# Start of the convolution layer: second-half squares shared between GpSimd and Vector, matmuls on constants added, a square-sum matmul moved

A Trainium2 kernel in raw Bass, reviewed for correctness before it was run.

## The reference

~~~python
import math
import jax, jax.numpy as jnp
from jax import lax
import numpy as np
D_MODEL = 1024
BATCH = 1
SEQ = 1024
DEPTH = 2
N_MIXERS = 2
N_CONV = (DEPTH + 1) // 2
N_ATTN = DEPTH // 2
CONV_WIDTH = 3
HEAD_DIM = 64
N_HEADS = D_MODEL // HEAD_DIM
Q_BLOCK = 128
RMS_EPS = 1e-6
kernel_name = "hybrid_shortconv_forgetting_attention"
def _rmsnorm(x, g):
    xf = x.astype(jnp.float32)
    inv = lax.rsqrt(jnp.mean(xf * xf, axis=-1, keepdims=True) + RMS_EPS)
    return (xf * inv * g.astype(jnp.float32)).astype(x.dtype)
def _short_conv_layer(x, norm_g, w_in, conv_w, w_out):
    h = _rmsnorm(x, norm_g)
    proj = jnp.einsum('bsd,de->bse', h, w_in)
    b_g, c_g, xin, z = jnp.split(proj, 4, axis=-1)
    u = c_g * xin
    y = lax.conv_general_dilated(
        u, conv_w[:, None, :].astype(u.dtype),
        window_strides=(1,), padding=[(CONV_WIDTH - 1, 0)],
        dimension_numbers=('NWC', 'WIO', 'NWC'),
        feature_group_count=D_MODEL)
    y = b_g * y * jax.nn.silu(z)
    return x + jnp.einsum('bse,ed->bsd', y, w_out)
def _forgetting_attention(q, k, v, log_f):
    S = q.shape[2]
    c = jnp.cumsum(log_f, axis=-1)
    scale = 1.0 / math.sqrt(HEAD_DIM)
    kpos = jnp.arange(S)
    neg = jnp.finfo(jnp.float32).min
    def block(i):
        start = i * Q_BLOCK
        qb = lax.dynamic_slice_in_dim(q, start, Q_BLOCK, axis=2)
        cb = lax.dynamic_slice_in_dim(c, start, Q_BLOCK, axis=2)
        s = jnp.einsum('bhqd,bhkd->bhqk', qb, k) * scale
        s = s + cb[..., :, None] - c[..., None, :]
        qpos = start + jnp.arange(Q_BLOCK)
        s = jnp.where(kpos[None, :] <= qpos[:, None], s, neg)
        p = jax.nn.softmax(s, axis=-1)
        return jnp.einsum('bhqk,bhkd->bhqd', p, v)
    out = lax.map(block, jnp.arange(S // Q_BLOCK))
    nb, b, h, qn, dh = out.shape
    return jnp.transpose(out, (1, 2, 0, 3, 4)).reshape(b, h, nb * qn, dh)
def _attn_layer(x, norm_g, w_in, b_f, q_g, k_g, w_out):
    B, S, D = x.shape
    h = _rmsnorm(x, norm_g)
    proj = jnp.einsum('bsd,de->bse', h, w_in)
    q = proj[..., 0 * D:1 * D]
    k = proj[..., 1 * D:2 * D]
    v = proj[..., 2 * D:3 * D]
    z = proj[..., 3 * D:4 * D]
    f_logit = proj[..., 4 * D:].astype(jnp.float32) + b_f.astype(jnp.float32)
    to_heads = lambda t: jnp.transpose(t.reshape(B, S, N_HEADS, HEAD_DIM), (0, 2, 1, 3))
    q = _rmsnorm(to_heads(q), q_g).astype(jnp.float32)
    k = _rmsnorm(to_heads(k), k_g).astype(jnp.float32)
    v = to_heads(v).astype(jnp.float32)
    log_f = jnp.transpose(jax.nn.log_sigmoid(f_logit), (0, 2, 1))
    o = _forgetting_attention(q, k, v, log_f)
    o = jnp.transpose(o, (0, 2, 1, 3)).reshape(B, S, D).astype(x.dtype)
    o = o * jax.nn.silu(z)
    return x + jnp.einsum('bse,ed->bsd', o, w_out)
def setup_inputs(seed: int = 0) -> dict:
    key = jax.random.key(seed)
    ks = jax.random.split(key, 12)
    D = D_MODEL
    s_d = D ** -0.5
    x = jax.random.normal(ks[0], (BATCH, SEQ, D), jnp.float32)
    conv_norm_g = 1.0 + 0.02 * jax.random.normal(ks[1], (N_CONV, D), jnp.float32)
    conv_w_in = jax.random.normal(ks[2], (N_CONV, D, 4 * D), jnp.float32) * s_d
    conv_w = jax.random.normal(ks[3], (N_CONV, CONV_WIDTH, D), jnp.float32) * (CONV_WIDTH ** -0.5)
    conv_w_out = jax.random.normal(ks[4], (N_CONV, D, D), jnp.float32) * s_d
    attn_norm_g = 1.0 + 0.02 * jax.random.normal(ks[5], (N_ATTN, D), jnp.float32)
    attn_w_in = jax.random.normal(ks[6], (N_ATTN, D, 4 * D + N_HEADS), jnp.float32) * s_d
    attn_b_f = jax.random.uniform(ks[7], (N_ATTN, N_HEADS), jnp.float32, 1.0, 4.0)
    attn_q_norm_g = 1.0 + 0.02 * jax.random.normal(ks[8], (N_ATTN, HEAD_DIM), jnp.float32)
    attn_k_norm_g = 1.0 + 0.02 * jax.random.normal(ks[9], (N_ATTN, HEAD_DIM), jnp.float32)
    attn_w_out = jax.random.normal(ks[10], (N_ATTN, D, D), jnp.float32) * s_d
    return {"x": x, "conv_norm_g": conv_norm_g, "conv_w_in": conv_w_in, "conv_w": conv_w,
            "conv_w_out": conv_w_out, "attn_norm_g": attn_norm_g, "attn_w_in": attn_w_in,
            "attn_b_f": attn_b_f, "attn_q_norm_g": attn_q_norm_g, "attn_k_norm_g": attn_k_norm_g,
            "attn_w_out": attn_w_out}
def reference(x, conv_norm_g, conv_w_in, conv_w, conv_w_out, attn_norm_g, attn_w_in,
              attn_b_f, attn_q_norm_g, attn_k_norm_g, attn_w_out):
    for i in range(DEPTH):
        j = i // N_MIXERS
        if i % N_MIXERS == 0:
            x = _short_conv_layer(x, conv_norm_g[j], conv_w_in[j], conv_w[j], conv_w_out[j])
        else:
            x = _attn_layer(x, attn_norm_g[j], attn_w_in[j], attn_b_f[j],
                            attn_q_norm_g[j], attn_k_norm_g[j], attn_w_out[j])
    return x
_drawn_inputs = setup_inputs
def setup_inputs(seed=0):
    import zlib
    import numpy as np
    out = dict(_drawn_inputs(seed))
    spreads = {}
    factors = {'attn_norm_g': 7.692, 'attn_q_norm_g': 8.0, 'attn_k_norm_g': 8.0}
    for name, (base, spread) in spreads.items():
        noise = np.random.default_rng([zlib.crc32(name.encode()), seed]).standard_normal(out[name].shape)
        drawn = base * np.exp(spread * noise) if base else spread * noise
        out[name] = __import__('jax').numpy.asarray(drawn.astype(out[name].dtype))
    for name, factor in factors.items():
        out[name] = (out[name] * factor).astype(out[name].dtype)
    return out
~~~

## The kernel before

This version passed the check below.

Parts that the change does not touch are left out, as marked.

~~~python
import concourse.bass as bass
from concourse import mybir
from contextlib import ExitStack
F32 = mybir.dt.float32
F32R = mybir.dt.float32r
BF16 = mybir.dt.bfloat16
ALU = mybir.AluOpType
ACT = mybir.ActivationFunctionType
AX = mybir.AxisListType
P = 128
D = 1024
S = 1024
KT = D // P
KH = KT // 2
NH = 16
DH = D // NH
PAIRS = NH // 2
HALF = S // 2
TAPS = 3
EPS = 1e-6
MASKED = -3.0e38
N_FORGET, N_AIN, N_AOUT = 0, 1, 4 * KT + 1
N_TILES = 5 * KT + 1
CONV_COLUMNS = [1, 2, 3, 0]
ATTN_COLUMNS = [0, 1, 3, 2]
B_PROJ, B_SCORE, B_PT, B_OUT, B_MISC = 0, 2, 4, 6, 7
PRODUCTS = 7
Q, G, E, F = 0, 1, 2, 3
BANK = (Q, G, E, Q, F, E, F)
OPENS = (True, True, True, False, True, False, False)
PER_STEP = 2 * PRODUCTS
CONV_STEPS = KT
RING = 5
ORDER = [0, 4, 1, 5, 2, 6, 3, 7]
BANKS = (0, 4, 1, 5, 2, 6, 3, 7)
B12_SLOT = 6
Y_SLOT = 3
STEPS = [(x, t) for x in range(2) for t in (3, 2, 1, 0)]
CHUNK0 = [0, 4, 7, 9, 10, 14, 17, 19]
CHUNKS = 20
# ... lines 41 to 44 left out
AHEAD = 4
BY_VECTOR, BY_GPSIMD = [0, 1, 2, 3, 6], [4, 5]
PER_AHEAD = KT - 1
AHEAD_PIECES = ([(u, k) for u in range(2) for k in range(KH)]
# ... lines 49 to 53 left out
def entry(sp, p, e):
    return ENTRIES0 + PER_STEP * (sp - 1) + 2 * p + e
OUT0 = entry(CONV_STEPS, 0, 0)
def out_entry(m, kh):
    return OUT0 + 2 * m + kh
ENTRIES = out_entry(KT, 0)
def group(sp, e):
    return 2 * (sp - 1) + e + 1
def hybrid(nc, x, w_cin, w_cout, w_ain, w_forget, w_aout, conv_gain, conv_taps, attn_gain, b_forget,
           q_gain, k_gain, out):
    x1_dram = nc.dram_tensor("x1_dram", [P, KT, S], F32, kind="Internal").ap()
    c_dram = nc.dram_tensor("c_dram", [NH, 4, S], F32, kind="Internal").ap()
    with ExitStack() as ctx:
        def sb(name, shape, dt=F32, where=ctx):
            return where.enter_context(nc.sbuf_tensor(name, shape, dt))
        def sem(name):
            return ctx.enter_context(nc.semaphore(name))
        ps = ctx.enter_context(nc.psum_tensor("ps", [P, 8, HALF], F32))
# ... lines 72 to 74 left out
        mean_d = sb("mean_d", [P, P])
        mean_h = sb("mean_h", [P, P], F32R)
        g1 = sb("g1", [P, KT])
        g1n = sb("g1n", [P, KT])
# ... lines 79 to 89 left out
        for b in range(PRODUCTS):
            if b == 3:
                start_ctx = ExitStack()
                x_sq = sb("x_sq", [P, 2 * KT, HALF], where=start_ctx)
                start_ctx.close()
            if b == 2:
# ... lines 96 to 143 left out
        forget_ctx = ExitStack()
        wf = sb("wf", [P, KT, 3 * NH], F32R, where=forget_ctx)
        wf_raw = sb("wf_raw", [P, KT, NH], where=forget_ctx)
        forget_ctx.close()
        w_raw = sb("w_raw", [P, 2, KT, P])
        w_hi0 = sb("w_hi0", [P, KT, P], F32R)
        w_lo0 = sb("w_lo0", [P, KT, P], F32R)
        osum = sb("osum", [P, HALF])
        sq_hi = sb("sq_hi", [P, HALF], F32R)
        y0 = sb("y0", [P, HALF])
        p_small = sb("p_small", [P, 2, 3 * P * 2])
        h_lo1 = sb("h_lo1", [P, KH, S], F32R)
        sb("ubuf_end", [P, 8])
        w_hi, w_lo = (w_hi0, w_hi1), (w_lo0, w_lo1)
        def hh(k):
            return h_hi[:, k, :]
        def hl(k):
            return (h_lo0, h_lo1)[k // KH][:, k % KH, :]
        s_const = sem("const_landed")
        s_ident = sem("identity_made")
        s_vconst = sem("constants_made")
        s_g1 = sem("conv_gain_landed")
        s_g1n = sem("conv_gain_scaled")
        s_x = [sem(f"x_landed{i}") for i in range(KT)]
        s_w0 = [sem(f"first_weights_landed{i}") for i in range(ENTRIES0)]
        s_raw = [sem(f"raw_landed{i}") for i in range(2)]
        s_rawo = [sem(f"out_weights_landed{i}") for i in range(2)]
        s_s = sem("weight_sums")
        s_ahi = sem("a_hi_made")
        s_alo = sem("a_lo_made")
        s_sqm = sem("squares_made")
        s_sqp2 = sem("squares_paired")
        s_sqa = sem("squares_summed")
        s_xln = sem("x_rsqrt_guessed")
        s_hn = [sem(f"block_normed{b}") for b in range(4)]
        s_t2 = [sem(f"block_summed{b}") for b in range(4)]
        s_bhi = [sem(f"b_hi_made{b}") for b in range(PRODUCTS)]
        s_blo = [sem(f"b_lo_made{b}") for b in range(PRODUCTS)]
        s_prod = sem("entries_used")
        s_q3 = sem("first_halves_done")
        s_ev = sem("first_step_evacuated")
        s_p0 = sem("p0_read")
        s_u = sem("u_read")
        s_c11 = sem("c11_made")
        s_v = sem("u_plus_p2_made")
        s_c22 = sem("c22_made")
        s_c12 = sem("c12_made")
        s_c21 = sem("c21_made")
        s_gat = sem("gating_steps")
        s_gate = sem("gate_made")
        s_yhi = sem("y_hi_made")
        s_ylo = sem("y_lo_made")
        s_xr = [sem(f"x_reloaded{i}") for i in range(KT)]
        s_co = sem("out_units_done")
        s_x1 = sem("x1_made")
        s_xsq = sem("x1_squares_made")
        s_xsa = sem("x1_squares_added")
        s_hh = sem("h_hi_made")
        s_h = sem("h_ready")
        s_wraw = [sem(f"w_landed{i}") for i in range(2)]
        s_whi = sem("w_hi_made")
        s_wlo = sem("w_lo_made")
        s_unit = sem("units_done")
        s_free = sem("last_reads_of_h")
        s_ms = sem("mean_square_done")
# ... lines 209 to 274 left out
        def entry_source(i):
            if i < ENTRIES0:
                return first_source(i)
            if i >= OUT0:
                m, kh = divmod(i - OUT0, 2)
                return raw[:, 0, m % 2, kh * KH:(kh + 1) * KH, :]
            p, e = divmod((i - ENTRIES0) % PER_STEP, 2)
# ... lines 282 to 294 left out
        GATING = 6
        @block.sync
        def _(sp):
# ... lines 298 to 411 left out
            def load_x1(m):
                if m == 0:
                    sp.wait_ge(s_spill, 16 * KT)
                    sp.wait_ge(s_qhi, 2 * PAIRS)
                    sp.wait_ge(s_stq, 2 * PAIRS)
                elif m == 1:
                    sp.wait_ge(s_khi, 2 * PAIRS)
                    sp.wait_ge(s_stk, 2 * PAIRS)
                elif m < AHEAD + 2:
                    sp.wait_ge(s_pre, 2 * (m - 2) + 2)
                else:
# ... lines 423 to 430 left out
            load_w(w_aout, N_AOUT + KT - 1, (N_AOUT + KT - 1) % 2, KT - 1)
            def store_out(m):
                if m < AHEAD:
                    sp.wait_ge(s_fin, 2 * m + 2)
                else:
                    sp.wait_ge(s_or, 2 * (m - AHEAD) + 2)
                sp.dma_start(out[:, m, :], y2[:, m, :]).then_inc(s_out, 16)
            store_out(AHEAD)
            load_x1(AHEAD + 2)
            for m in range(AHEAD):
                store_out(m)
            store_out(AHEAD + 1)
            load_x1(AHEAD + 3)
            for m in range(AHEAD + 2, KT - 1):
                store_out(m)
            for h in range(2):
                sp.wait_ge(s_or, 2 * (KT - 1 - AHEAD) + h + 1)
                sp.dma_start(out[:, KT - 1, halves(h)], y2[:, KT - 1, halves(h)]).then_inc(s_out, 16)
            sp.wait_ge(s_out, 16 * (KT + 1))
        @block.tensor
        def _(pe):
            mm = nc.tensor.matmul
            def unit_part(slot, bank, h, ks, mov_hi, mov_lo, ready=None, when=None, end=KT - 1):
                last = None
                for at, k in enumerate(ks):
                    if ready is not None:
                        pe.wait_ge(ready, when[k])
                    for st, mov in ((w_hi, mov_hi), (w_hi, mov_lo), (w_lo, mov_hi)):
                        last = mm(ps[:, bank, :], st[slot][:, k, :], mov(k)[:, halves(h)],
                                  start=(at == 0 and (when or k == 0) and st is w_hi and mov is mov_hi),
                                  stop=(k == end and st is w_lo))
                return last
            def square_sum(h, j, n):
                pe.wait_ge(s_sqp2, j + 1 if h == 0 else 4 + 3 * j + 3)
                mm(ps[:, F + 4 * h, :], mean_d[:, :], x_sq[:, h * KT + j * KT // n, :],
                   start=(j == 0), stop=(j == n - 1)).then_inc(s_sqa, 1)
            def three(bank, i, b, k, first, last):
                for st, mov in ((a_hi, b_hi[b]), (a_hi, b_lo[b]), (a_lo, b_hi[b])):
                    ins = mm(ps[:, bank, :], st[:, i % RING, k, :], mov[:, k, :],
                             start=(first and st is a_hi and mov is b_hi[b]),
                             stop=(last and st is a_lo), skip_group_check=True)
                return ins
            pe.wait_ge(s_vconst, 1)
            for j in range(4):
                square_sum(0, j, 4)
            for k in range(KH):
                pe.wait_ge(s_blo[0], k + 1)
                for t in range(4):
                    if k == 0:
                        pe.wait_ge(s_alo, t + 1)
                    three(BANKS[t], t, 0, k, k == 0, False)
                for j in ((), (0, 1), (), ())[k]:
                    square_sum(1, j, 2)
            for t in range(4):
                if t == 2:
                    pe.wait_ge(s_hn[0], KH)
                    pe.wait_ge(s_hn[1], KH)
                if t == 3:
                    pe.wait_ge(s_hn[2], KH)
                    pe.wait_ge(s_hn[3], KH)
                for k in range(KH):
                    pe.wait_ge(s_blo[B12_SLOT], k + 1)
                    last = three(BANKS[4 + t], t, B12_SLOT, k, k == 0, False)
                last.then_inc(s_prod, 1)
            for t in range(4):
                pe.wait_ge(s_alo, 4 + t + 1)
                for k in range(KH):
                    pe.wait_ge(s_blo[1], k + 1)
                    last = three(BANKS[t], 4 + t, 1, k, False, k == KH - 1)
                last.then_inc(s_q3, 1)
            for t in range(4):
                for k in range(KH):
                    pe.wait_ge(s_blo[5], k + 1)
                    last = three(BANKS[4 + t], 4 + t, 5, k, False, k == KH - 1)
                last.then_inc(s_prod, 1)
            for sp in range(1, CONV_STEPS):
                for p in range(PRODUCTS):
                    for e in range(2):
                        n, done = entry(sp, p, e), group(sp, e)
                        pe.wait_ge(s_alo, n + 1)
                        if sp == 1 and p in (0, 1, 2, 4):
                            pe.wait_ge(s_ev, 2 * (0, 1, 2, 4).index(p) + e + 1)
                        if sp > 1 and p == 0:
                            pe.wait_ge(s_u, done - 2)
                        if sp > 1 and p == 1:
# ... lines 516 to 531 left out
            def conv_out(m, h, ks, first, last):
# ... lines 533 to 538 left out
                for k in ks:
# ... lines 540 to 542 left out
                    for st, mov in ((a_hi, b_hi), (a_hi, b_lo), (a_lo, b_hi)):
                        ins = mm(ps[:, BANKS[u % 8], :], st[:, i, k % KH, :], mov[Y_SLOT + s][:, 2 * c + h, :],
                                 start=(first and k == ks[0] and st is a_hi and mov is b_hi),
                                 stop=(last and k == ks[-1] and st is a_lo), skip_group_check=True)
# ... lines 547 to 560 left out
            for h in range(2):
                for k in range(KT):
                    pe.wait_ge(s_h, 2 * k + h + 1)
                    for mov in (hh, hl):
                        last = mm(ps[0:3 * NH, 4 + h, :], wf[:, k, :], mov(k)[:, halves(h)],
                                  start=(k == 0 and mov is hh), stop=(k == KT - 1 and mov is hl))
                last.then_inc(s_unit, 1)
            pe.wait_ge(s_xsa, 2 * KT)
            for h in range(2):
                mm(ps[:, 6 + h, :], mean_d[:, :], acc[:, halves(h)], start=True, stop=True).then_inc(s_ms, 1)
            def scores(it, i, par):
                pair = it - 1
# ... lines 573 to 584 left out
                for c in range(n):
                    bank = B_SCORE + (c if t >= 2 else par)
                    last_c = c == n - 1
                    for a, b in ((q1, k1), (q2, k2)):
                        last = mm(ps[:, bank, 0:w], a[:, side, qs:qs + P],
                                  b[:, side, c * w:(c + 1) * w], start=(a is q1), stop=(a is q2))
                last.then_inc(s_sc, 1)
# ... lines 592 to 610 left out
            def pv(it, i, c):
# ... lines 612 to 620 left out
                for kp in range(2):
                    skip = P if kp and c == t else 0
                    for mov in (pt_hi, pt_lo):
                        last = mm(ps[:, B_OUT, at + skip:at + 2 * P], v_st[:, side, 2 * c + kp, :],
                                  mov[:, g % 2, kp * 2 * P:(kp + 1) * 2 * P - skip],
                                  start=(c == 0 and kp == 0 and mov is pt_hi),
                                  stop=(c == t and kp == 1 and mov is pt_lo))
                last.then_inc(s_pv, 1)
            def head_square(it, u):
# ... lines 630 to 634 left out
                pe.wait_ge(s_sql, 4 * it + u + 1)
                mm(ps[:, B_MISC, :], mean_h[:, :], sq_hi[:, :], start=True, stop=False)
                mm(ps[:, B_MISC, :], mean_h[:, :], sq_lo[:, :], start=False, stop=True).then_inc(s_ssq, 1)
            def transpose_v(side):
                r = DH * side
# ... lines 640 to 644 left out
            def unit_start(it, i):
                if i % 2 == 0:
                    pe.wait_ge(s_wlo, N_AIN + 4 * it + i // 2 + 1)
                if i < 2:
                    if counted(4 * it - 1 + i):
                        pe.wait_ge(s_vz, 4 * it - 1 + i)
                elif i < 6:
                    pe.wait_ge(s_qkraw, 4 * it + i - 1)
                else:
                    pe.wait_ge(s_vz, 4 * it + i - 5)
            def piece(it, i, p):
# ... lines 656 to 658 left out
                if p == KT - 1:
                    last.then_inc(s_unit, 1)
                elif i == 7:
                    last.then_inc(s_free, 1)
            def out_ahead(f):
# ... lines 664 to 679 left out
            def pieces(it, i, proj, ps_):
                for p in ps_:
                    if proj:
                        piece(it, i, p)
                    elif p < PER_AHEAD:
                        out_ahead(PER_AHEAD * i + p)
            def iteration(it, proj, att, before):
# ... lines 687 to 743 left out
            for u in range(2 * AHEAD):
# ... lines 745 to 747 left out
                for st, mov in ((w7_hi, hh), (w7_hi, hl), (w7_lo, hh)):
                    last = mm(ps[:, B_SCORE + u % 4, :], st[:, m, :], mov(KT - 1)[:, halves(h)],
                              start=(st is w7_hi and mov is hh), stop=(st is w7_lo))
                last.then_inc(s_tail, 1)
# ... lines 752 to 761 left out
        def _(act):
            A = nc.scalar.activation
# ... lines 764 to 770 left out
            def squared(c):
                h, k = divmod(c, KT)
                act.wait_ge(s_x[c // 2], 16)
                A(x_sq[:, c, :], xy[:, k, halves(h)], ACT.Square).then_inc(s_sqm, 1)
            def a_high(i):
                if i < ENTRIES0:
                    act.wait_ge(s_w0[i], 16)
                elif i >= OUT0:
                    m = (i - OUT0) // 2
                    act.wait_ge(s_rawo[m % 2], 16 * (m // 2 + 1))
                else:
# ... lines 782 to 785 left out
                    else:
                        act.wait_ge(s_s, 8 * (sp - 1) + (2 * e + p - 1 if p < 4 else 4 + 2 * (p - 4) + e + 1))
                if i - RING >= OUT0:
                    act.wait_ge(s_co, 2 * ((i - RING - OUT0) // 2) + 2)
                elif i >= RING:
                    act.wait_ge(s_prod, i - RING + 1)
                A(a_hi[:, i % RING, :, :], entry_source(i), ACT.Copy).then_inc(s_ahi, 1)
# ... lines 793 to 797 left out
            def b_high(b, k, part=0):
                at = block_at(b, k)
                if b == B12_SLOT and part == 0:
                    act.wait_ge(s_hn[2], k + 1)
                    at = xy[:, k, halves(1)]
                elif b in (2, 3, 4, 6):
                    act.wait_ge(s_t2[(2, 3, 4, 6).index(b)], k + 1)
                else:
# ... lines 806 to 848 left out
            def h_high(u):
                m, h = divmod(u, 2)
                act.wait_ge(s_x1, u + 1)
                if u == 0:
                    act.wait_ge(s_const, 16 * 7)
                    act.wait_ge(s_prod, OUT0)
                A(hh(m)[:, halves(h)], xy[:, m, halves(h)], ACT.Copy, scale=g2[:, m:m + 1]).then_inc(s_hh, 1)
            act.wait_ge(s_vconst, 1)
# ... lines 857 to 1112 left out
                A(h_hi[:, k, cols], y2[:, k, cols], ACT.Copy).then_inc(s_y2h, 1)
            iteration(0, True, False, False)
            iteration(1, True, True, False)
            for it in range(2, PAIRS - 1):
                iteration(it, True, True, True)
            iteration(PAIRS - 1, True, True, True, last=True)
            iteration(PAIRS, False, True, True)
            pt_split(PAIRS, 7, 0)
            out_copy(PAIRS, 7)
            y2_split(KT - 1, 0)
            y2_split(KT - 1, 1)
            w7_copy(AHEAD - 1)
            for n in range(N_AOUT + AHEAD + 1, N_TILES):
                split_w(n, n % 2, n // 2)
        @block.vector
        def _(dve):
            v = nc.vector
            TT, TS, STT = v.tensor_tensor, v.tensor_scalar, v.scalar_tensor_tensor
            steps = [0]
            def own(ins):
                steps[0] += 1
                ins.then_inc(s_dve, 1)
                dve.wait_ge(s_dve, steps[0])
            v.memset(mean_d[:, :], 1.0 / D)
            v.memset(eps_col[:, :], EPS)
            for a in range(2):
                for b in range(2):
                    v.memset(mean_h[a * DH:(a + 1) * DH, b * DH:(b + 1) * DH].bitcast(F32), 1.0 / DH if a == b else 0.0)
            v.memset(mask_bf[:, :], 0.0).then_inc(s_vconst, 1)
            v.memset(ubuf[:, 0:2], 0.0)
            dve.wait_ge(s_g1, 16)
            TS(g1n[:, :], g1[:, :], -0.5, None, ALU.mult).then_inc(s_g1n, 1)
            def add_squares(n, c, step):
                dve.wait_ge(s_sqm, c + step + 1)
                if step == 2:
                    dve.wait_ge(s_sqp2, n)
                TT(x_sq[:, c, :], x_sq[:, c, :], x_sq[:, c + step, :], ALU.add).then_inc(s_sqp2, 1)
            def x_refine(h):
                dve.wait_ge(s_xln, 2 * h + 2)
                own(TT(rs_t[:, h, :], x_g[:, h, :], x_g[:, h, :], ALU.mult))
                own(STT(rs_t[:, h, :], ps[:, F + 4 * h, :], EPS, rs_t[:, h, :], ALU.add, ALU.mult))
                own(STT(ps[:, F + 4 * h, :], rs_t[:, h, :], 3.0, x_g[:, h, :], ALU.subtract, ALU.mult))
            def normed(m, h):
                STT(xy[:, m, halves(h)], xy[:, m, halves(h)], g1n[:, m:m + 1], ps[:, F + 4 * h, :],
                    ALU.mult, ALU.mult).then_inc(s_hn[m // KH + 2 * h if h == 0 else 2 + m // KH], 1)
            def b_low(b, k, part=0):
                dve.wait_ge(s_bhi[b], KH * part + k + 1)
                at = xy[:, k, halves(1)] if b == B12_SLOT and part == 0 else block_at(b, k)
                TT(b_lo[b][:, k, :], at, b_hi[b][:, k, :].bitcast(F32), ALU.subtract).then_inc(s_blo[b], 1)
            def t1(k):
                dve.wait_ge(s_blo[0], k + 1)
                dve.wait_ge(s_hn[2], k + 1)
                TT(xy[:, k, halves(0)], xy[:, k, halves(1)], xy[:, k, halves(0)], ALU.subtract)\
                    .then_inc(s_t2[0], 1)
            def t2(k):
                dve.wait_ge(s_t2[0], k + 1)
                dve.wait_ge(s_blo[2], k + 1)
                dve.wait_ge(s_hn[3], k + 1)
                TT(xy[:, k, halves(0)], xy[:, KH + k, halves(1)], xy[:, k, halves(0)], ALU.subtract)\
                    .then_inc(s_t2[1], 1)
            def t3(k):
                dve.wait_ge(s_t2[0], k + 1)
                dve.wait_ge(s_blo[B12_SLOT], k + 1)
                TT(xy[:, k, halves(1)], xy[:, KH + k, halves(1)], xy[:, k, halves(1)], ALU.subtract)\
                    .then_inc(s_t2[2], 1)
            def t4(k):
                dve.wait_ge(s_t2[1], k + 1)
                dve.wait_ge(s_blo[1], k + 1)
                TT(xy[:, KH + k, halves(0)], xy[:, KH + k, halves(0)], xy[:, k, halves(0)], ALU.subtract)\
                    .then_inc(s_t2[3], 1)
            def sums(sp, e):
# ... lines 1184 to 1187 left out
                a11, a21, a22 = (raw[:, e, t, h * KH:(h + 1) * KH, :] for t, h in ((0, 0), (1, 0), (1, 1)))
                TT(s_t[:, e, 0, :, :], a21, a22, ALU.add).then_inc(s_s, 1)
                dve.wait_ge(s_s, at + 1)
                TT(s_t[:, e, 1, :, :], s_t[:, e, 0, :, :], a11, ALU.subtract).then_inc(s_s, 1)
# ... lines 1192 to 1205 left out
            def c11(sp, e):
                at = group_at(sp, e)[0]
                dve.wait_ge(s_prod, entry(sp, 1, e) + 1)
                dve.wait_ge(s_p0, group(sp, e))
                TT(at, ps[:, 4 * e + G, :], at, ALU.add).then_inc(s_c11, 1)
            def u_p2(sp, e):
                _, _, u, at = group_at(sp, e)
                dve.wait_ge(s_prod, entry(sp, 2, e) + 1)
                dve.wait_ge(s_u, group(sp, e))
                TT(at, ps[:, 4 * e + E, :], u, ALU.add).then_inc(s_v, 1)
            def c22(sp, e):
                at = group_at(sp, e)[3]
                dve.wait_ge(s_prod, entry(sp, 4, e) + 1)
                dve.wait_ge(s_v, group(sp, e))
                TT(at, ps[:, 4 * e + F, :], at, ALU.add).then_inc(s_c22, 1)
            def c12(sp, e):
                _, at, u, _ = group_at(sp, e)
                dve.wait_ge(s_prod, entry(sp, 5, e) + 1)
                TT(at, ps[:, 4 * e + E, :], u, ALU.add).then_inc(s_c12, 1)
            def c21(sp, e):
                at = group_at(sp, e)[2]
                dve.wait_ge(s_prod, entry(sp, 6, e) + 1)
                dve.wait_ge(s_c12, group(sp, e))
                TT(at, ps[:, 4 * e + F, :], at, ALU.add).then_inc(s_c21, 1)
            def conv(sp):
                j, at = ORDER[sp], GATING * sp
# ... lines 1232 to 1237 left out
                for i in range(TAPS):
                    w = taps[:, TAPS - 1 - i, j:j + 1]
                    us = ubuf[:, 2 - i:2 - i + S]
                    dve.wait_ge(s_gat, at + 1 + i)
                    if i == 0:
                        TS(ca[:, :], us, w, None, ALU.mult).then_inc(s_gat, 1)
                    else:
                        STT(ca[:, :], us, w, ca[:, :], ALU.mult, ALU.add).then_inc(s_gat, 1)
            def gated(sp):
                j, at = ORDER[sp], GATING * sp
                if sp:
                    dve.wait_ge(s_gate, group(sp, 1))
                    dve.wait_ge(s_c21, group(sp, 1))
                else:
                    dve.wait_ge(s_ev, 8)
                dve.wait_ge(s_gat, at + 4)
                TT(ca[:, :], ca[:, :], zbuf[:, :], ALU.mult).then_inc(s_gat, 1)
                dve.wait_ge(s_gat, at + 5)
                TT(xy[:, j, :], xy[:, j, :], ca[:, :], ALU.mult).then_inc(s_gat, 1)
            def y_low(m):
                dve.wait_ge(s_yhi, ORDER.index(m) + 1)
                TT(y_at(b_lo, m), xy[:, m, :].rearrange("p (a n) -> p a n", a=2), y_at(b_hi, m).bitcast(F32),
                   ALU.subtract).then_inc(s_ylo, 1)
            def x1_add(u):
                m, h = divmod(u, 2)
                dve.wait_ge(s_co, u + 1)
                dve.wait_ge(s_xr[m], 16)
                TT(xy[:, m, halves(h)], ps[:, BANKS[u % 8], :], xy[:, m, halves(h)], ALU.add).then_inc(s_x1, 1)
            def h_low(u):
                m, h = divmod(u, 2)
                dve.wait_ge(s_hh, u + 1)
                STT(hl(m)[:, halves(h)], xy[:, m, halves(h)], g2[:, m:m + 1],
                    hh(m)[:, halves(h)].bitcast(F32), ALU.mult, ALU.subtract).then_inc(s_h, 1)
            for n in range(4):
                add_squares(n, 2 * n, 1)
            dve.wait_ge(s_g1n, 1)
            x_refine(0)
            normed(0, 0)
            normed(1, 0)
            add_squares(4, 8, 1)
            b_low(0, 0)
            normed(2, 0)
            add_squares(5, 10, 1)
            b_low(0, 1)
            normed(3, 0)
            add_squares(6, 8, 2)
            b_low(0, 2)
            add_squares(7, 12, 1)
            b_low(0, 3)
            add_squares(8, 14, 1)
            add_squares(9, 12, 2)
            for k in range(KH):
                normed(KH + k, 0)
            x_refine(1)
            normed(0, 1)
            normed(1, 1)
            for k in range(KH):
                b_low(B12_SLOT, k)
                if k < 2:
                    normed(k + 2, 1)
            for k in range(KH):
                normed(KH + k, 1)
            for k in range(KH):
                b_low(1, k)
            for k in range(KH):
                b_low(5, k)
            for k in range(KH):
                t1(k)
            for k in range(KH):
                b_low(2, k)
                t2(k)
                t3(k)
            for k in range(KH):
                b_low(3, k)
                t4(k)
                b_low(4, k)
            dve.wait_ge(s_const, 16 * 7)
            own(TS(gq[:, :], gq[:, :], -0.5 / DH ** 0.5, None, ALU.mult))
            own(TS(gk[:, :], gk[:, :], -0.5, None, ALU.mult))
            sums(1, 0)
            sums(1, 1)
            conv(0)
            gated(0)
            late_sums(1)
# ... lines 1322 to 1360 left out
            own(STT(t, inv[:, :], -0.5, inv[:, :], ALU.mult, ALU.mult))
            own(STT(ms, ms, EPS, t, ALU.add, ALU.mult))
            own(STT(inv[:, :], ms, 1.5, inv[:, :], ALU.add, ALU.mult))
            dve.wait_ge(s_spill, 16 * KT)
            def forget(part):
                f, m0, ones = p_big[0:NH, 0, :], p_big[0:NH, 1, :], y2[0:NH, KT - 1, :]
                if part == 0:
                    dve.wait_ge(s_fc, 1)
                    for h in range(2):
                        ins = TT(f[:, halves(h)], ps[0:NH, 4 + h, :], m0[:, halves(h)], ALU.add)
                    ins.then_inc(s_f, 1)
                    dve.wait_ge(s_f, 1)
                    TT(f, f, inv[0:NH, :], ALU.mult).then_inc(s_f, 1)
                    dve.wait_ge(s_f, 2)
                    TS(f, f, b_f[:, :], None, ALU.add).then_inc(s_f, 1)
                    dve.wait_ge(s_f, 3)
                    TS(m0, f, 0.0, None, ALU.min).then_inc(s_f, 1)
# ... lines 1378 to 1382 left out
                if part == 2:
                    dve.wait_ge(s_clear, 9)
                    dve.wait_ge(s_f, 6)
                    v.tensor_tensor_scan(f, ones, m0, 0.0, ALU.mult, ALU.add).then_inc(s_f, 1)
                if part == 3:
                    dve.wait_ge(s_fa, 3)
# ... lines 1389 to 1391 left out
            def row_max(it, i, par):
# ... lines 1393 to 1398 left out
                own_block = ps[:, bank, end - P:end]
                TT(own_block, own_block, mask_bf[:, 0:P], ALU.add).then_inc(s_mk, 1)
                dve.wait_ge(s_mk, 16 * pair + 2 * i + par + 1)
                if t >= 2:
# ... lines 1403 to 1419 left out
            def out_sum(it, i):
                side, t = STEPS[i]
                r = DH * side
                dve.wait_ge(s_oc, 4 * (it - 1) + 2 * side + (1 if t == 2 else 2))
                TT(osum[r:r + DH, :], ps[0:DH, B_OUT, :], osum[r:r + DH, :], ALU.add).then_inc(s_os, 1)
            def out_gate(it, i):
                pair = it - 1
# ... lines 1427 to 1441 left out
            NEWTON = 3
            def refine(it, u, base, local, between=None):
# ... lines 1444 to 1448 left out
                dve.wait_ge(s_dve, base + local + 1)
                STT(ms, ms, EPS, newton[:, :], ALU.add, ALU.mult).then_inc(s_dve, 1)
                if between:
                    row_max(it, between, 0)
# ... lines 1453 to 1539 left out
            def add_ahead(u):
# ... lines 1541 to 1544 left out
                TT(y2[:, m, halves(h)], ps[:, B_PROJ + h, :], (qn, kn)[m % 2][:, halves(h)],
                   ALU.add).then_inc(s_pre, 1)
            first = steps[0] + iteration(0, True, False, False, steps[0])
            per = iteration(1, True, True, False, first)
# ... lines 1549 to 1560 left out
            def add_out(m, h):
# ... lines 1562 to 1565 left out
                TT(y2[:, m, halves(h)], ps[:, bank, :], (qn, kn)[m % 2][:, halves(h)],
                   ALU.add).then_inc(s_or, 1)
            add_out(AHEAD, 0)
            add_out(AHEAD, 1)
            for u in range(2 * AHEAD):
                m, h = divmod(u, 2)
                dve.wait_ge(s_tail, u + 1)
                dve.wait_ge(s_pre, u + 1)
                TT(y2[:, m, halves(h)], ps[:, B_SCORE + u % 4, :], y2[:, m, halves(h)],
                   ALU.add).then_inc(s_fin, 1)
            for m in range(AHEAD + 1, KT):
                for h in range(2):
                    add_out(m, h)
        @block.gpsimd
        def _(pool):
            g = nc.gpsimd
            TT = g.tensor_tensor
            g.memset(ident[:, :], 0.0).then_inc(s_ident, 1)
            pool.wait_ge(s_ident, 1)
            g.affine_select(out=ident[:, :], in_=ident[:, :], compare_op=ALU.not_equal, fill=1.0, base=0,
                            pattern=[[-1, P]], channel_multiplier=1).then_inc(s_ident, 1)
            pool.wait_ge(s_vconst, 1)
            pool.wait_ge(s_ident, 2)
            g.affine_select(out=mask_bf[:, :], in_=mask_bf[:, :], compare_op=ALU.is_ge, fill=MASKED,
                            base=0, pattern=[[-1, P]], channel_multiplier=1)
            g.tensor_copy(ident_bf[:, :], ident[:, :]).then_inc(s_ident, 1)
            def a_low(i):
                pool.wait_ge(s_ahi, i + 1)
                TT(a_lo[:, i % RING, :, :], entry_source(i), a_hi[:, i % RING, :, :].bitcast(F32),
                   ALU.subtract).then_inc(s_alo, 1)
            def x1_sum(u):
                h = u % 2
                pool.wait_ge(s_xsq, u + 1)
                if u:
                    pool.wait_ge(s_xsa, u)
                TT(acc[:, halves(h)], acc[:, halves(h)], sq2[:, u % 2, :], ALU.add).then_inc(s_xsa, 1)
            for i in range(OUT0):
                a_low(i)
            pool.wait_ge(s_alo, OUT0)
            g.memset(acc[:, :], 0.0).then_inc(s_zero, 1)
            g.memset(wf[:, :, NH:2 * NH].bitcast(F32), 0.0).then_inc(s_wz, 1)
            for i in range(OUT0, OUT0 + RING):
                a_low(i)
            pool.wait_ge(s_zero, 1)
            for m in range(KT):
                after = [i for i in (out_entry(m, 0) + RING, out_entry(m, 1) + RING) if i < ENTRIES]
                if m == 0:
                    for i in after:
                        a_low(i)
                x1_sum(2 * m)
                if m:
                    for i in after:
                        a_low(i)
                x1_sum(2 * m + 1)
                if m == 2:
                    pool.wait_ge(s_whi, N_FORGET + 1)
                    TT(wf[:, :, 2 * NH:3 * NH], wf_raw[:, :, :], wf[:, :, 0:NH].bitcast(F32),
                       ALU.subtract).then_inc(s_wlo, 1)
                if m == 6:
                    pool.wait_ge(s_whi, N_AIN + 1)
                    TT(w_lo[1][:, :, :], w_raw[:, 1, :, :], w_hi[1][:, :, :].bitcast(F32),
                       ALU.subtract).then_inc(s_wlo, 1)
            pool.wait_ge(s_co, 2 * KT)
            pool.wait_ge(s_xsa, 2 * KT)
            cleared = 0
            for rows, value in ((DH, 0.0), (4, 1.0)):
                for side in range(2):
                    r = DH * (1 - side)
                    for st in (q2, k2):
                        if cleared:
                            pool.wait_ge(s_clear, cleared)
                        g.memset(st[r:r + rows, side, :].bitcast(F32), value).then_inc(s_clear, 1)
                        cleared += 1
            pool.wait_ge(s_clear, 8)
            pool.wait_ge(s_spill, 16 * KT)
            g.memset(y2[0:NH, KT - 1, :], 1.0).then_inc(s_clear, 1)
            pool.wait_ge(s_clear, 9)
            def w_low(n, slot):
                pool.wait_ge(s_whi, n + 1)
                TT(w_lo[slot][:, :, :], w_raw[:, slot, :, :], w_hi[slot][:, :, :].bitcast(F32),
                   ALU.subtract).then_inc(s_wlo, 1)
            def normalise(it, i, par):
                pair = it - 1
                w = keys(STEPS[i][1], par)
                col = 2 * (i % 2) + par
                pool.wait_ge(s_rd, 16 * pair + 2 * i + par + 1)
                p = (p_big if i % 2 == 0 else p_small)[:, par, 0:w]
                if w == S:
# ... lines 1654 to 1657 left out
            def square_lo(it, u):
                pool.wait_ge(s_qsq, 4 * it + u + 1)
                TT(sq_lo[:, :], sq_raw[:, :], sq_hi[:, :].bitcast(F32), ALU.subtract)\
                    .then_inc(s_sql, 1)
            def stack_k_lo(pair, side):
                r = DH * side
                pool.wait_ge(s_khi, 2 * pair + side + 1)
                TT(k2[r:r + DH, side, :], kn[r:r + DH, :], k1[r:r + DH, side, :].bitcast(F32),
                   ALU.subtract).then_inc(s_stk, 1)
                pool.wait_ge(s_stk, 2 * pair + side + 1)
            def y2_low(k):
                pool.wait_ge(s_y2h, k + 1)
                TT(hl(k), y2[:, k, :], hh(k).bitcast(F32), ALU.subtract).then_inc(s_y2l, 1)
            def iteration(it, proj, att):
                for i in range(8):
# ... lines 1673 to 1682 left out
                    if att and i == 1 and proj:
                        pool.wait_ge(s_pn, 16 * it - 13)
                        stack_k_lo(it - 1, 1)
                    if not proj and i == 2:
                        pool.wait_ge(s_pn, 16 * it - 11)
                        stack_k_lo(it - 1, 1)
                    if proj and i == 7:
                        if att:
                            pool.wait_ge(s_pn, 16 * it - 1)
                        else:
                            pool.wait_ge(s_wlo, N_AIN + 4 * it + 5)
                        stack_k_lo(it, 0)
                    if att:
# ... lines 1696 to 1707 left out
def kernel(**inputs):
# ... lines 1709 to 1733 left out
    for name, a in laid_out.items():
        a = np.ascontiguousarray(a)
        arrays[f"in_{name}"] = a
        args.append(nc.dram_tensor(f"in_{name}", a.shape, mybir.dt.from_np(a.dtype), kind="ExternalInput").ap())
    args.append(nc.dram_tensor("out", (P, KT, S), F32, kind="ExternalOutput").ap())
# ... lines 1739 to 1742 left out
~~~

## The change

The opening RMS norm needs the squares of x summed over two halves of the sequence. Vector was doing all the pairwise adds between its normalising steps. Most second-half adds now go to GpSimd, between its first low-part subtractions, and Vector keeps only the last two. TensorE runs fifty matmuls on a constant matrix while it waits for the first normalised block, so that its clock stays up. The second of the two second-half square-sum matmuls moves to a later point in the first product, where its inputs should be ready.

~~~diff
--- before.py
+++ after.py
@@ -172,8 +172,10 @@
         s_ahi = sem("a_hi_made")
         s_alo = sem("a_lo_made")
         s_sqm = sem("squares_made")
         s_sqp2 = sem("squares_paired")
+        s_sqg = sem("second_squares_paired_by_gpsimd")
+        s_sqv = sem("second_squares_paired_by_vector")
         s_sqa = sem("squares_summed")
         s_xln = sem("x_rsqrt_guessed")
         s_hn = [sem(f"block_normed{b}") for b in range(4)]
         s_t2 = [sem(f"block_summed{b}") for b in range(4)]
@@ -459,10 +461,18 @@
                         last = mm(ps[:, bank, :], st[slot][:, k, :], mov(k)[:, halves(h)],
                                   start=(at == 0 and (when or k == 0) and st is w_hi and mov is mov_hi),
                                   stop=(k == end and st is w_lo))
                 return last
+            def on_constants(n):
+                for _ in range(n):
+                    mm(ps[:, 1, 0:P], mean_h[:, :], mean_h[:, :], start=True, stop=True)
             def square_sum(h, j, n):
-                pe.wait_ge(s_sqp2, j + 1 if h == 0 else 4 + 3 * j + 3)
+                if h == 0:
+                    pe.wait_ge(s_sqp2, j + 1)
+                elif j == 0:
+                    pe.wait_ge(s_sqg, 3)
+                else:
+                    pe.wait_ge(s_sqv, 2)
                 mm(ps[:, F + 4 * h, :], mean_d[:, :], x_sq[:, h * KT + j * KT // n, :],
                    start=(j == 0), stop=(j == n - 1)).then_inc(s_sqa, 1)
             def three(bank, i, b, k, first, last):
                 for st, mov in ((a_hi, b_hi[b]), (a_hi, b_lo[b]), (a_lo, b_hi[b])):
@@ -472,16 +482,19 @@
                 return ins
             pe.wait_ge(s_vconst, 1)
             for j in range(4):
                 square_sum(0, j, 4)
+            on_constants(50)
             for k in range(KH):
                 pe.wait_ge(s_blo[0], k + 1)
                 for t in range(4):
                     if k == 0:
                         pe.wait_ge(s_alo, t + 1)
                     three(BANKS[t], t, 0, k, k == 0, False)
-                for j in ((), (0, 1), (), ())[k]:
-                    square_sum(1, j, 2)
+                    if (k, t) == (1, 3):
+                        square_sum(1, 0, 2)
+                    if (k, t) == (2, 0):
+                        square_sum(1, 1, 2)
             for t in range(4):
                 if t == 2:
                     pe.wait_ge(s_hn[0], KH)
                     pe.wait_ge(s_hn[1], KH)
@@ -1141,13 +1154,17 @@
             v.memset(mask_bf[:, :], 0.0).then_inc(s_vconst, 1)
             v.memset(ubuf[:, 0:2], 0.0)
             dve.wait_ge(s_g1, 16)
             TS(g1n[:, :], g1[:, :], -0.5, None, ALU.mult).then_inc(s_g1n, 1)
-            def add_squares(n, c, step):
-                dve.wait_ge(s_sqm, c + step + 1)
-                if step == 2:
-                    dve.wait_ge(s_sqp2, n)
-                TT(x_sq[:, c, :], x_sq[:, c, :], x_sq[:, c + step, :], ALU.add).then_inc(s_sqp2, 1)
+            def add_squares(c):
+                dve.wait_ge(s_sqm, c + 2)
+                TT(x_sq[:, c, :], x_sq[:, c, :], x_sq[:, c + 1, :], ALU.add).then_inc(s_sqp2, 1)
+            def add_last_squares():
+                dve.wait_ge(s_sqm, 2 * KT)
+                TT(x_sq[:, 14, :], x_sq[:, 14, :], x_sq[:, 15, :], ALU.add).then_inc(s_sqv, 1)
+                dve.wait_ge(s_sqv, 1)
+                dve.wait_ge(s_sqg, 4)
+                TT(x_sq[:, 12, :], x_sq[:, 12, :], x_sq[:, 14, :], ALU.add).then_inc(s_sqv, 1)
             def x_refine(h):
                 dve.wait_ge(s_xln, 2 * h + 2)
                 own(TT(rs_t[:, h, :], x_g[:, h, :], x_g[:, h, :], ALU.mult))
                 own(STT(rs_t[:, h, :], ps[:, F + 4 * h, :], EPS, rs_t[:, h, :], ALU.add, ALU.mult))
@@ -1268,26 +1285,22 @@
                 dve.wait_ge(s_hh, u + 1)
                 STT(hl(m)[:, halves(h)], xy[:, m, halves(h)], g2[:, m:m + 1],
                     hh(m)[:, halves(h)].bitcast(F32), ALU.mult, ALU.subtract).then_inc(s_h, 1)
             for n in range(4):
-                add_squares(n, 2 * n, 1)
+                add_squares(2 * n)
             dve.wait_ge(s_g1n, 1)
             x_refine(0)
             normed(0, 0)
             normed(1, 0)
-            add_squares(4, 8, 1)
             b_low(0, 0)
             normed(2, 0)
-            add_squares(5, 10, 1)
             b_low(0, 1)
             normed(3, 0)
-            add_squares(6, 8, 2)
             b_low(0, 2)
-            add_squares(7, 12, 1)
             b_low(0, 3)
-            add_squares(8, 14, 1)
-            add_squares(9, 12, 2)
-            for k in range(KH):
+            normed(KH, 0)
+            add_last_squares()
+            for k in range(1, KH):
                 normed(KH + k, 0)
             x_refine(1)
             normed(0, 1)
             normed(1, 1)
@@ -1598,9 +1611,21 @@
                 pool.wait_ge(s_xsq, u + 1)
                 if u:
                     pool.wait_ge(s_xsa, u)
                 TT(acc[:, halves(h)], acc[:, halves(h)], sq2[:, u % 2, :], ALU.add).then_inc(s_xsa, 1)
-            for i in range(OUT0):
+            def add_squares(n, c, step):
+                pool.wait_ge(s_sqm, c + step + 1)
+                if step == 2:
+                    pool.wait_ge(s_sqg, n)
+                TT(x_sq[:, c, :], x_sq[:, c, :], x_sq[:, c + step, :], ALU.add).then_inc(s_sqg, 1)
+            for i in range(3):
+                a_low(i)
+            add_squares(0, 8, 1)
+            a_low(3)
+            add_squares(1, 10, 1)
+            add_squares(2, 8, 2)
+            add_squares(3, 12, 1)
+            for i in range(4, OUT0):
                 a_low(i)
             pool.wait_ge(s_alo, OUT0)
             g.memset(acc[:, :], 0.0).then_inc(s_zero, 1)
             g.memset(wf[:, :, NH:2 * NH].bitcast(F32), 0.0).then_inc(s_wz, 1)
~~~

## The check

The check is the build for the chip, then a run in the instruction-level simulator with its race detector on. The run must end, and the outputs must be finite and agree with the reference within bounds. The ways it can end:

A. it passes
B. a data race: two accesses to the same memory (SBUF, PSUM or DRAM) that nothing orders, a PSUM bank conflict among them
C. a semaphore race: a wait that different increments can meet, or an increment or clear that is not ordered with a wait and can change what the wait sees
D. deadlock or hang: instructions wait on each other for ever, whether the build finds the cycle, the simulator stops, or the run times out
E. NaN or inf turns up in an output or on the way
F. wrong values: finite, but they differ from the reference by more than the check allows
G. a read of memory that was never written or still holds another tile's data, or an access out of bounds
H. the build refuses the kernel: no space, an operand or instruction that the hardware rules do not allow, or a check of the builder such as low-precision accumulation
I. the chip stops the program with an error

## The review, before the run

**Sums and indices.** `square_sum(1, j, 2)` reads `x_sq[:, 8]` and `x_sq[:, 12]`.
- GpSimd does 8+=9, 10+=11, 8+=10 and 12+=13. Vector does 14+=15 and 12+=14.
- Slots 8 and 12 therefore hold the same four-term sums, grouped as before, so the numerics do not move.
- The first half keeps four pair adds into slots 0, 2, 4 and 6, matching `j * KT // 4`.

**Waits on the squares.** `s_sqm` counts ACT squares in order.
- GpSimd waits for 10, 12, 11 and 14 before touching 8/9, 10/11, 8/10 and 12/13.
- Vector waits for `2 * KT` = 16 before 14/15.
- The first-half wait, `c + 2`, equals the old `c + step + 1`.

**`s_sqg`.** Only GpSimd increments it, four times.
- The third add waits for `n` = 2, after both of its inputs.
- TensorE waits for 3 before slot 8. Vector waits for 4 before slot 12.
- Increments from one in-order engine without a wait between them are the pattern `s_alo` already uses.

**`s_sqv`.** Vector increments it twice. It waits for 1 before reading slot 14 again, and TensorE waits for 2 before slot 12.

**`s_sqp2`.** It now ends at 4 instead of 10. The visible waits ask for `j + 1`, at most 4. A wait for more in the omitted lines would hang, but none is visible.

**Reuse of `x_sq`.** Its context closes at once, so later product buffers, probably `b_hi[3]` onwards, lie over it. GpSimd is the new accessor.
- Vector waits for `s_sqg` 4 before `x_refine(1)`, and `t1` to `t4` come later on Vector.
- ACT's `b_high` for blocks 3 and 4 waits on `s_t2`, so GpSimd's last access is ordered first.
- TensorE's reads are ordered through `s_sqa` and `s_xln`, as before.

**Bank 1.** `on_constants` writes `ps[:, 1, 0:P]`.
- The square sums use banks 3 and 7. The first product uses `BANKS[0:4]` = 0, 4, 1, 5.
- Bank 1's first real matmul is t=2, k=0 with `start=True`, later on the same engine. It discards the constants, because a starting matmul clears the bits of the whole bank (PSUM page of the Trainium skill).
- No other engine reads bank 1 in between, and each constant matmul closes its own group.
- `mean_h` is fully written by four memsets ahead of the one that raises `s_vconst`, which TensorE has waited for. `mean_d` relied on the same order.

**Open group in bank 7.** It starts at (1,3) and stops at (2,0). Only matmuls into bank 0 come between.

**Deadlock.** This deserves the least trust, because ACT's order is mostly omitted.
- `a_low(3)` now sits behind `s_sqm` 10, and TensorE needs `s_alo` 4 at k=0, t=3. The old Vector program already put `s_sqm` 10 before `b_low(0, 0)`, so ACT cannot need TensorE's k=0 products to reach ten squares.
- `a_low(4)` sits behind `s_sqm` 14, first needed in the third phase. The old code needed 14 before `b_low(0, 3)`, which is earlier.
- `square_sum(1, 1)` needs `s_sqv` 2, after `b_low(0, 3)` and sixteen squares. The old wait for `s_sqp2` 10 needed both before k=2.
- The new edge is Vector waiting for `s_sqg` 4, which needs `a_high(3)`. A cycle would require ACT to issue `a_high(3)` after work that needs `normed(5, 0)` or later. That is very unlikely, since the first product needs entry 3 at once.

**Moved `normed(KH, 0)`.** It no longer follows the wait for sixteen squares. It overwrites `xy[:, 4, halves(0)]`, read by square 4, and Vector's first four adds already waited for `s_sqm` 8. `s_hn[1]` still gets four increments.

**The rest.** `a_low` still covers 0 to `OUT0 - 1` in order. GpSimd touches SBUF only. Two more semaphores should fit: fewer than a hundred are visible in the listed part, against the 256 on the core, of which some are reserved.

Chances: A 92%, B 2%, C 1%, D 2%, E 0.5%, F 0.5%, G 0.5%, H 1%, I 0.5%.

Forecast: A

## The result

The version passed the check. It also gave the right result on a Trainium2 chip.

## Why

No earlier try and no run with a part left out is shown. The explanation therefore rests on the code, and on one simulator pass and one right result on a chip.

**Split counters.** In the old code Vector made all ten adds, so `s_sqp2` had one ordered source. Now two engines add, and each has a counter of its own: `s_sqp2` for Vector's four first-half adds, `s_sqg` for GpSimd's four and `s_sqv` for Vector's last two. TensorE's `pe.wait_ge(s_sqp2, j + 1)`, `pe.wait_ge(s_sqg, 3)` and `pe.wait_ge(s_sqv, 2)` can each be met in one way only. Had all ten adds still incremented `s_sqp2`, a count of 7 could have been Vector's adds into slots 0, 2, 4, 6 and 14 and two GpSimd adds, and TensorE could have read slot 8 too early (not run).

**Slot 12.** GpSimd writes it with its fourth add, `add_squares(3, 12, 1)`, and Vector then adds slot 14 to it. Two lines order that: `dve.wait_ge(s_sqg, 4)` for GpSimd's result, and `dve.wait_ge(s_sqv, 1)` for Vector's own previous result. A wait for 3 would have left the write of slot 12 unordered with its read. Dropping the second would have left a read after a write on one engine, which the VectorE page of the Trainium skill says needs a semaphore (neither was run).

**Same sums.** Slot 8 becomes (8+9)+(10+11) and slot 12 becomes (12+13)+(14+15), grouped as before. TensorE still reads slots 8 and 12 for the second half.

**Order across engines.** On GpSimd, `a_low(3)` stands after an add that waits for ten squares, and `a_low(4)` after one that waits for fourteen. The old Vector program waited for ten before `b_low(0, 0)` and for fourteen before `b_low(0, 3)`. So ACT already had to make those squares without those low parts. `add_last_squares()` stands after `b_low(0, 3)`, so TensorE's wait for `s_blo[0]` at k=2 does not depend on it. Placing it ahead of `b_low(0, 2)` would still have been free of a cycle on the lines shown, but it could have delayed the product (not run).

**Bank 1.** The constant matmuls write bank 1 before the first product. Its `t` = 2, `k` = 0 matmul there runs later on the same engine with `start` set, so the constants do not enter the sum. A bank holding an open group, or one whose first product matmul did not start afresh, would have corrupted the result (not run).

**Bank 7.** The square-sum group opens after (1, 3) and closes after (2, 0). The matmuls between them go to bank 0. Bank 7 is not used by a product until the B12 product's last group, which waits for `s_hn[2]` and `s_hn[3]`.

**Early normalise.** `normed(KH, 0)` overwrites the first half of `xy[:, 4, :]`. Vector has already waited for eight squares, which includes the one that reads that half. The second-half squares read `halves(1)`.

**Memory under `x_sq`.** Its context closes at once, so later allocations can lie over it. GpSimd's last access precedes `s_sqg` 4, which Vector awaits before `x_refine(1)`. Anything gated by second-half normalising or later follows it.

The evidence does not settle the exact placement of ACT's `a_high(3)`, or which buffers lie over `x_sq`, from the lines printed. The pass shows that the schedule ended, with no race reported and the outputs within the bounds. Whether the change saves time is not shown.

## On a chip

The version gave the right result on a Trainium2 chip, so correctness there is not left to the simulator alone. Neither run shows whether the fifty matmuls keep the array's clock up, or whether GpSimd and Vector adds with two SBUF inputs block each other; the SBUF page of the Trainium skill describes that blocking as a stall, in which the second instruction waits until the first finishes.

## The review in hindsight

The forecast was right. The step that decided it was under **Deadlock**: the review compared new waits with ones that the old program already had, as in "The old Vector program already put `s_sqm` 10 before `b_low(0, 0)`". It then isolated an edge that was really new, Vector waiting for `s_sqg` 4, and said what a cycle would need. It did not discuss TensorE's wait for `s_sqg` 3 there; that needs `a_low(3)`, which TensorE already awaited at k=0, and twelve squares, which the old Vector program awaited before `b_low(0, 1)`.

The accounting of `s_sqg` and `s_sqv` against their waits, and the slot-by-slot sum, answered the race and wrong-value questions for the adds themselves.

Two steps were looser than they read. The reuse of `x_sq` names only blocks 3 and 4 while saying "probably `b_hi[3]` onwards"; the wider bound, which its bullet on `x_refine(1)` already holds, is that Vector's wait for `s_sqg` 4 precedes every second-half normalise. The semaphore total of fewer than a hundred also takes a value for `ENTRIES0`, which is not printed. Neither changed the outcome.

## What to carry to other kernels

When work that raised one counter is divided between engines, check that each wait can still be met in one way only, as with a counter for each engine here, and that every consumer is ordered, directly or through other waits, after the last write of its slot, with earlier writers of that slot ordered before that write. For each wait put in front of existing work, look for an older wait that already demanded the same progress at the same point or earlier, and then examine the edges that are left. Before scratch matmuls go into a bank, check that the first real matmul there starts its group afresh later on the same engine, that the bank holds no open group and no data still wanted, and that no other engine reads or writes the bank meanwhile.
